# A change to a kernel

A Trainium2 kernel in Tile. Each change is traced through the code before it is run; then its result is given, and at the end why.

## The inputs

From the reference program:

~~~python
D_MODEL = 1024
BATCH = 1
SEQ = 512
DEPTH = 2
GRID_W = 64
CTX_LEN = 256
EPS = 1e-6
F32 = jnp.float32
MIX_WIDTH = D_MODEL
GROUP_W = MIX_WIDTH // 4
A_WIDTH = GROUP_W
A_HD = 64
A_HEADS = A_WIDTH // A_HD
MLP_CHUNK = 128
B_WIDTH = GROUP_W
B_HD = 64
B_HEADS = B_WIDTH // B_HD
GATE_RANK = 16
GATE_TEMP = 16.0
GLA_CHUNK = 64
C_WIDTH = GROUP_W
S5_IN = 16
S5_GROUPS = C_WIDTH // S5_IN
S5_STATE = 64
DT_MIN = 1e-3
DT_MAX = 1e-1
D_WIDTH = GROUP_W
MLA_HEADS = 4
MLA_NOPE = 64
MLA_ROPE = 32
MLA_V = D_WIDTH // MLA_HEADS
MLA_Q_RANK = 224
MLA_KV_RANK = 96
ROPE_BASE = 10000.0
Q_BLOCK = 128
D_FF = 2816
CONV_W = 3
A_COLS = 2 * A_WIDTH
B_COLS = 4 * B_WIDTH + 2 * GATE_RANK
C_COLS = C_WIDTH
D_COLS = MLA_Q_RANK + MLA_KV_RANK + MLA_ROPE
IN_COLS = A_COLS + B_COLS + C_COLS + D_COLS
SPLITS = (A_COLS, A_COLS + B_COLS, A_COLS + B_COLS + C_COLS)
kernel_name = "hybrid_headgroup_diffusion_block"
~~~

The reference program's inputs, by name, type and shape:

~~~text
x: float32 [1, 512, 1024]
c: float32 [1, 1024]
ctx: float32 [1, 256, 1024]
c_ctx: float32 [1024]
w_mod: float32 [2, 1024, 6144]
b_mod: float32 [2, 6144]
g_pre_mix: float32 [2, 1024]
g_post_mix: float32 [2, 1024]
g_pre_ffn: float32 [2, 1024]
g_post_ffn: float32 [2, 1024]
w_in: float32 [2, 1024, 2176]
sgu_norm: float32 [2, 4, 64]
sgu_w: float32 [2, 4, 128, 128]
sgu_b: float32 [2, 4, 128]
gla_w_gate: float32 [2, 2, 16, 256]
gla_b_gate: float32 [2, 2, 256]
gla_norm: float32 [2, 4, 64]
s5_a_re: float32 [2, 2, 16, 64]
s5_a_im: float32 [2, 2, 16, 64]
s5_log_dt: float32 [2, 2, 16]
s5_b_re: float32 [2, 2, 16, 64, 16]
s5_b_im: float32 [2, 2, 16, 64, 16]
s5_c_re: float32 [2, 2, 16, 16, 64]
s5_c_im: float32 [2, 2, 16, 16, 64]
s5_d: float32 [2, 16, 16]
s5_w_glu: float32 [2, 256, 256]
s5_b_glu: float32 [2, 256]
mla_q_norm: float32 [2, 224]
mla_w_uq: float32 [2, 224, 384]
mla_kv_norm: float32 [2, 96]
mla_w_ukv: float32 [2, 96, 512]
w_out: float32 [2, 1024, 1024]
ffn_w_up: float32 [2, 1024, 5632]
ffn_conv_w: float32 [2, 3, 5632]
ffn_conv_b: float32 [2, 5632]
ffn_w_down: float32 [2, 2816, 1024]
~~~

## The kernel

This version passes the check below. Parts that the changes do not touch are left out, as marked.

~~~python
from contextlib import nullcontext
from itertools import chain
from types import SimpleNamespace
import numpy as np
import concourse.bass as bass
import concourse.tile as tile
from concourse import mybir
F32 = mybir.dt.float32
F32R = mybir.dt.float32r
I32 = mybir.dt.int32
U8 = mybir.dt.uint8
AF = mybir.ActivationFunctionType
ALU = mybir.AluOpType
AX = mybir.AxisListType
PSUM = bass.MemoryType.PSUM
L = 2
D = 1024
NX, NCX = 512, 256
T = NX + NCX
KT = D // 128
FF = 2816
MFF = FF // 128
EPS = 1e-6
CHUNKS = [6, 6, 6, 4]
NCH = T // 8
KDVE = 5
PB = 3
XK, RK, KS = 4, 7, KT
AHD = 0
# ... lines 30 to 36 stand in the diff
    off, o = {}, 0
    for n, s in sizes:
        off[n] = (o, s)
        o += s
    return off, o
COLS, NCOLS = _offsets([
    ("bmod", 48), ("gpm", 8), ("gqm", 8), ("gpf", 8), ("gqf", 8),
    ("cw0", 44), ("cw1", 44), ("cw2", 44), ("cb", 44),
    ("bgate", 4), ("gnb", 2), ("gna", 2), ("bglu", 2), ("qn", 2), ("kvn", 1),
])
SM, NSM = _offsets([
    ("wsp", 512), ("bsp", 256), ("wuq", 1024), ("wukv", 512), ("wglu", 512), ("wg", 512),
    ("cx", 512), ("cy", 512), ("bre", 512), ("bim", 512), ("are", 32), ("aim", 32), ("ldt", 32),
    ("dd", 64),
])
CST, NCST = _offsets([("ident", 128), ("m2", 64), ("rope", 512), ("pk", 128)])
NC0 = 192
def w_units():
    u, o = {}, 0
    for n in WIN_U:
        c = 128 if n == "ck" else 256
        u["in", n] = (o, 8, c)
        o += 8 * c
    for j in range(4):
        u["out", j] = (o, 8, 256)
        o += 2048
    for m in range(MFF):
        u["up", m] = (o, 8, 256)
        o += 2048
    for c, n in enumerate(CHUNKS):
        for j in range(4):
            u["down", c, j] = (o, n, 256)
            o += n * 256
    return u, o
WU, NW = w_units()
TAG_BUFS = {"pg": 2, "pb2": 1, "pb1": 2, "px2": 1, "pc1": 2, "pd2": 1, "pe2": 2, "pd1": 2, "pf": 6, "pn": 2, "pn4": 1, "pm": 3}
class Net:
    def __init__(self, tc, a):
        self.tc, self.nc, self.a = tc, tc.nc, a
        self.uid = 0
        self.psd = {}
        self.gate = None
        self.uf = {}
    def pool(self, name, bufs=1, space=None, side=None):
        kw = {} if space is None else {"space": space}
        if side:
            kw["side"] = side
        return self.tc.tile_pool(name=name, bufs=bufs, reuse_waits="tile", **kw)
    def t(self, pool, shape, tag, dt=F32, bufs=None):
        self.uid += 1
        bufs = bufs or TAG_BUFS.get(tag)
        kw = {} if bufs is None else {"bufs": bufs}
        return pool.tile(list(shape), dt, tag=tag, name=f"{tag}_{self.uid}", **kw)
# ... lines 90 to 92 left out
    def load_sm(self, l, name, tile_ap, rows=(0, 128)):
        o, n = SM[name]
        self.nc.sync.dma_start(tile_ap, self.a["sm"][l, rows[0]:rows[1], o:o + n])
# ... lines 96 to 101 left out
    def rsqrt_dve(self, pool, src, n, scale, tag):
        stt, ts = self.nc.vector.scalar_tensor_tensor, self.nc.vector.tensor_scalar
        x, t, y = (self.t(pool, [128, n], tag + z) for z in "xty")
        yi = self.t(pool, [128, n], tag + "i", I32)
        ts(x[:], src, scale, EPS, op0=ALU.mult, op1=ALU.add)
        ts(yi[:], x[:].bitcast(I32), -0.5, 1597463007.0, op0=ALU.mult, op1=ALU.add)
        v = yi[:].bitcast(F32)
        for _ in range(3):
            stt(t[:], x[:], -0.5, v, op0=ALU.mult, op1=ALU.mult)
            self.nc.vector.tensor_tensor(t[:], t[:], v, op=ALU.mult)
            stt(y[:], t[:], 1.5, v, op0=ALU.add, op1=ALU.mult)
# ... lines 113 to 134 left out
    def load_w(self, l, key, i, n=1):
        o, nk, c = WU[key]
        w = nk * 128
        raw = self.t(self.wp, [128, 1024], "raw", bufs=4)
# ... lines 139 to 142 left out
        raw = self.load_w(l, key, i)
        return self.split(raw, raw.shape[1] * raw.shape[2], space)
    def h2_space(self):
        return [self.t(self.hp, [128, KT, 256], x, F32R)[:].rearrange("p k t -> p (k t)") for x in ("hh2", "hl2")]
    def split(self, src, n, space=None):
        nc = self.nc
        hi, lo = space or (self.t(self.wp, [128, 1024], x, F32R, bufs=3) for x in ("whi", "wlo"))
# ... lines 150 to 153 left out
        nc.vector.tensor_tensor(lv, src, hv.bitcast(F32), op=ALU.subtract)
# ... lines 155 to 174 left out
    def mod_tile(self, l, m, which=(0, 1), after=None, gate=None):
        raw = self.t(self.wp, [128, D], "rawm", bufs=2)
# ... lines 177 to 183 left out
    def mod_dot(self, l, wt, m, w):
        junk = self.t(self.wp, [128, D], "junk", mybir.dt.bfloat16, bufs=1)
        self.nc.vector.scalar_tensor_tensor(junk[:], wt, 1.0, self.silu[w][:], op0=ALU.mult, op1=ALU.mult,
                                            accum_out=self.modacc[l][:, w, m:m + 1])
    def mod_rows(self, pair, acc, k, halves):
        for q in range(4):
            self.nc.tensor.matmul(acc[32 * q:32 * q + 2, :], self.ct[:, k, :],
                                  halves[q // 2][:, q % 2 * 512:q % 2 * 512 + 512], start=k == 0, stop=k == KT - 1)
# ... lines 192 to 202 left out
    def mod_pair(self, pair, after):
        acc = self.t(self.psp, [128, 512], "pb1")
        self.nc.vector.memset(acc[:], 0.0)
        for k in range(KT):
            tiles = [self.t(self.cp, [128, D], f"silu{w}") if k % 2 == 0 else
                     self.t(self.wp, [128, D], "rawm", bufs=2) for w in range(2)]
# ... lines 209 to 212 left out
            yield
        row = self.t(self.wp, [128, 512], "junk", bufs=1)
# ... lines 215 to 217 left out
        yield
# ... lines 219 to 240 left out
    def square(self, pool, acc, v, x=""):
        sq = self.t(pool, [128, 2, 256], ("nsq" if acc else "nsa") + x, bufs=2 if acc and not x else 1)
# ... lines 243 to 247 left out
    def sums(self, pool, psp, ptag, width, pv, x="", acc=None):
        ps = self.t(psp, [128, width], ptag)
        if acc is None:
            for i in range(KT // 2):
# ... lines 252 to 264 left out
    def pool_copy(self, pool, pb, x=""):
        sb = self.t(pool, [128, 256], "npb" + x, bufs=1)
        self.nc.scalar.copy(sb[:], pb)
        return sb[:]
    def norms(self, l, part, g, yp, xp, pool, psp, store=None, pre=None):
        ps = self.sums(pool, psp, "pn", 512, yp, "o")
        yield
        pb = self.rstd(pool, ps, "o")
        yield
        acc = self.post_norm(l, part, g, yp, xp, pool, pb, pre)
        if store:
            store(g)
        if pre:
            ps = self.sums(pool, psp, "pn", 512, xp, acc=acc)
            yield
            pb = self.rstd(pool, ps)
            yield
            self.modulate(*pre, g, xp, pool, pb)
    def weave(self, script, units, chains):
        units = list(units)
        for s in script:
            if s != "u":
                next(chains[int(s)], None)
            elif units:
                units.pop(0)()
        for u in units:
            u()
        for c in chains:
            for _ in c:
                pass
    def modulate(self, l, part, g, pv, pool, pb, kdve=KDVE):
        nc = self.nc
        self.new_h(g)
        sb = self.pool_copy(pool, pb) if kdve < KT else None
        for k in KORDER:
            xk = pv(k // 2)[:, k % 2, :]
            u = self.t(pool, [128, 256], "nu", bufs=3)
            sh, sc = self.modc(l, part, k, g), self.modc(l, part + 1, k, g)
            hh, hl = self.hh[g][:, k, :], self.hl[g][:, k, :]
            if k >= kdve:
                w = self.t(pool, [128, 256], "nw", bufs=2)
                nc.gpsimd.tensor_tensor(u[:], xk, sb, op=ALU.mult)
                nc.scalar.activation(hh, u[:], AF.Identity, bias=sh, scale=sc)
                nc.scalar.activation(w[:], u[:], AF.Identity, bias=sh, scale=sc)
                nc.gpsimd.tensor_tensor(hl, w[:], hh.bitcast(F32), op=ALU.subtract)
            else:
                nc.vector.scalar_tensor_tensor(u[:], xk, sc, pb, op0=ALU.mult, op1=ALU.mult)
                nc.scalar.activation(hh, u[:], AF.Identity, bias=sh)
                self.hlast = nc.vector.scalar_tensor_tensor(hl, u[:], sh, hh.bitcast(F32), op0=ALU.add,
                                                            op1=ALU.subtract)
    def new_hx(self):
        self.hx = [self.t(self.hp, [128, 2, KT * 256], x, F32R) for x in ("hhx", "hlx")]
    def new_h(self, g):
        if g < 2:
            self.hh[g], self.hl[g] = (v[:, g].rearrange("p (k t) -> p k t", k=KT) for v in self.hx)
        else:
            self.hh[g] = self.t(self.hp, [128, KT, 256], f"hh{g}", F32R)
            self.hl[g] = self.t(self.hp, [128, KT, 256], f"hl{g}", F32R)
    def post_norm(self, l, part, g, yp, xp, pool, pb, squares):
        acc, seen = None, set()
        nc = self.nc
        sb = self.pool_copy(pool, pb, "o")
        for k in KORDER:
            yk, xk = yp(k // 2)[:, k % 2, :], xp(k // 2)[:, k % 2, :]
            u = self.t(pool, [128, 256], "nuo", bufs=2)
            gate = self.modc(l, part, k, g)
            if k >= KDVE:
                nc.gpsimd.tensor_tensor(u[:], yk, sb, op=ALU.mult)
                nc.scalar.activation(u[:], u[:], AF.Copy, scale=gate)
                nc.gpsimd.tensor_tensor(xk, xk, u[:], op=ALU.add)
            else:
                nc.vector.scalar_tensor_tensor(u[:], yk, gate, pb, op0=ALU.mult, op1=ALU.mult)
                nc.vector.tensor_tensor(xk, xk, u[:], op=ALU.add)
            seen.add(k)
# ... lines 339 to 361 stand in the diff
        n = 32
# ... lines 363 to 369 stand in the diff
            return small.setdefault(tag, early[:, len(small) * n:len(small) * n + n])
        are, aim, ldt = sm("are"), sm("aim"), sm("ldt")
        self.load_sm(l, "are", are[:])
# ... lines 373 to 382 stand in the diff
        for c in (6.28125, 1.93500518798828125e-3, 3.01991598100e-7):
            stt(zi[:], kk[:], -c, zi[:], op0=ALU.mult, op1=ALU.add)
        ts(zi[:], zi[:], 3.1415925, -3.1415925, op0=ALU.min, op1=ALU.max)
        nc.scalar.activation(cs[:], zi[:], AF.Abs)
# ... lines 387 to 393 stand in the diff
            return pw[:, ri, 1, 8 - j - m + 1:8 - j + 1, :]
        for d in range(2):
            dsl = slice(d * 16, (d + 1) * 16)
            nc.vector.memset(at(0, d, 0), 1.0)
            nc.vector.memset(at(1, d, 0), 0.0)
            tt(at(0, d, 1)[:, 0, :], mag[:, dsl], cs[:, dsl], op=ALU.mult)
# ... lines 400 to 418 stand in the diff
            ts(nr[:, dsl], at(0, d, 1)[:, 0, :], -1.0, None, op0=ALU.add)
            tt(t1[:, dsl], at(1, d, 1)[:, 0, :], aim[:, dsl], op=ALU.mult)
            tt(fr[:, dsl], nr[:, dsl], are[:, dsl], op=ALU.mult)
            tt(fr[:, dsl], fr[:, dsl], t1[:, dsl], op=ALU.add)
            tt(fi[:, dsl], at(1, d, 1)[:, 0, :], are[:, dsl], op=ALU.mult)
            tt(t1[:, dsl], nr[:, dsl], aim[:, dsl], op=ALU.mult)
            tt(fi[:, dsl], fi[:, dsl], t1[:, dsl], op=ALU.subtract)
        tt(dn[:], are[:], are[:], op=ALU.mult)
        tt(t1[:], aim[:], aim[:], op=ALU.mult)
        tt(dn[:], dn[:], t1[:], op=ALU.add)
        nc.vector.reciprocal(dn[:], dn[:])
        tt(fr[:], fr[:], dn[:], op=ALU.mult)
        tt(fi[:], fi[:], dn[:], op=ALU.mult)
        lo, hi = slice(0, 64), slice(64, 128)
        ev = self.s5d[l]
        def ld(nm, d, tag):
            dst = tl(tag, (128, 16, 16))
            o = SM[nm][0] + d * 256
            with self.behind(self.gate):
                nc.sync.dma_start(dst[:].rearrange("p a b -> p (a b)"), self.a["sm"][l, :, o:o + 256])
            return dst
        first = [ld(x, 1, y) for x, y in (("bre", "bx"), ("bim", "by"), ("cx", "cx"), ("cy", "cy"))]
        yield
        cp = self.t(p, [128, 4, 128], "es", bufs=1)[:, :2].rearrange("p r (m g) -> p r m g", m=8)
        for gh in range(2):
            ps_, gs = slice(gh * 64, gh * 64 + 64), slice(gh * 8, gh * 8 + 8)
            for d in range(2):
                jj = 8 if d == 0 else 0
# ... lines 447 to 462 stand in the diff
        for r in range(2):
            nc.vector.tensor_copy(lam[:, :, 0, r], cp[:, 0])
        nc.vector.tensor_copy(lam[:, :, 1, 0], cp[:, 1])
        ts(lam[:, :, 1, 1], cp[:, 1], -1.0, None, op0=ALU.mult)
        nc.sync.dma_start(self.s5d[l]["L"], lam.rearrange("p m j r c -> p (m j r c)"))
        diag = tl("dd", (128, 4, 16))
        self.load_sm(l, "dd", diag[:].rearrange("p a b -> p (a b)"))
        for d in (1, 0):
            ea, eb = (tl(x, (128, 9, 16)) for x in ("ea", "eb"))
            nc.vector.tensor_copy(ea[lo], pw[lo, 0, d])
            nc.vector.tensor_copy(ea[hi], pw[hi, 1, d])
            ts(eb[lo], pw[lo, 1, d], -1.0, None, op0=ALU.mult)
# ... lines 475 to 491 stand in the diff
            bb = tl("bb", (128, 16 * 16 + 16))
            nc.vector.memset(bb[:, 256:], 0.0)
            nc.vector.tensor_copy(bb[lo, :256], bbr[lo].rearrange("p a b -> p (a b)"))
            nc.vector.tensor_copy(bb[hi, :256], bbi[hi].rearrange("p a b -> p (a b)"))
            kp = None
            for g0 in range(0, 16, 4):
                yield
                if kp is None:
                    kp = self.t(psp, [128, 512], p1)
                gs = slice(g0, g0 + 4)
                sh = [128, 4, 9, 16]
                gt, g2 = four("gt"), four("gt2")
                def co(c):
                    return c[:, :, gs].rearrange("p j g -> p g j").unsqueeze(3).to_broadcast(sh)
                tt(gt, cx[:, gs, :].unsqueeze(2).to_broadcast(sh), co(ea), op=ALU.mult)
                tt(g2, cy[:, gs, :].unsqueeze(2).to_broadcast(sh), co(eb), op=ALU.mult)
                tt(gt, gt, g2, op=ALU.add)
                jo, ko = 1 - d, d
                nc.sync.dma_start(ev["G"][:, d, gs, :],
                                  gt[:, :, jo:jo + 8, :].rearrange("p g j o -> p g (j o)"))
                for q in range(4):
                    nc.tensor.matmul(kp[32 * q:32 * q + 32, g0 * 32:g0 * 32 + 128],
                                     bb[:, (g0 + q) * 16:(g0 + q) * 16 + 32],
                                     gt[:, q, ko:ko + 8, :].rearrange("p j o -> p (j o)"),
                                     start=True, stop=True)
                sh2 = [128, 4, 8, 16]
                et = self.t(p, sh2, "et", bufs=1)
                e2 = four("gt2", 8)
                def ce(c):
                    return c[:, d:d + 8, gs].rearrange("p j g -> p g j").unsqueeze(3).to_broadcast(sh2)
                tt(et[:], bbr[:, gs].unsqueeze(2).to_broadcast(sh2), ce(ea), op=ALU.mult)
                tt(e2, bbi[:, gs].unsqueeze(2).to_broadcast(sh2), ce(eb), op=ALU.mult)
                tt(et[:], et[:], e2, op=ALU.add)
                pe = self.t(psp, [128, 512], p1)
                for g in range(4):
                    nc.tensor.transpose(pe[:, g * 128:g * 128 + 128], et[:, g].rearrange("p s i -> p (s i)"), self.ident)
                es = self.t(p, [128, 4, 128], "es", bufs=1)
                nc.scalar.copy(es[:].rearrange("p g c -> p (g c)"), pe[:])
                nc.sync.dma_start(ev["E"][:, d, gs, :], es[:])
            nc.scalar.copy(ks[:].rearrange("p a b -> p (a b)"), kp[:])
            if d == 1:
                tt(diag[:], diag[:], ks[:, :, 112:128], op=ALU.add)
            else:
                tt(ks[:, :, 0:16], ks[:, :, 0:16], diag[:], op=ALU.add)
            o, n = ((112, 128), (0, 112))[d]
            for q in range(4):
                nc.sync.dma_start(ev["K"][q, :, :, o:o + n], ks[32 * q:32 * q + 16, :, :n])
    def mixer_c(self, l, uf, store, p, psp, p1, ctx_out):
        nc = self.nc
        tt = nc.vector.tensor_tensor
# ... lines 542 to 545 left out
        def load_e(d, gh):
            E = self.t(p, [128, 8, 128], "s5e", bufs=2)
            nc.sync.dma_start(E[:], ev["E"][:, d, gh * 8:gh * 8 + 8])
            return E
        def load_k(g0):
            TB = self.t(p, [128, 4, 128], "s5t", bufs=2)
# ... lines 552 to 639 left out
        for g0 in range(0, 16, 4):
            G = self.t(p, [128, 2, 4, 128], "s5e", bufs=2)
# ... lines 642 to 662 left out
        wg = self.t(p, [128, 2, 4, 128], "s5e", bufs=2)[:].rearrange("p a b c -> p (a b c)")[:, :512]
# ... lines 664 to 669 left out
        for m in range(2):
# ... lines 671 to 679 left out
            store(m, th)
    def mixer_b(self, l, e, gl, pg, psp, ctx_out):
        nc = self.nc
        tt, ts, stt = nc.vector.tensor_tensor, nc.vector.tensor_scalar, nc.vector.scalar_tensor_tensor
# ... lines 684 to 695 left out
        for hp in range(2):
            for h in (2 * hp, 2 * hp + 1):
# ... lines 698 to 703 left out
                ts(tmp[:, h % 2], ps[:, :T], b, 0.0, op0=ALU.add, op1=ALU.min)
# ... lines 705 to 707 left out
            for h in (2 * hp, 2 * hp + 1):
                ga, gm = gates[:, h], tmp[:, h % 2]
                tt(gm, gm, ga, op=ALU.subtract)
# ... lines 711 to 713 left out
                tt(gm[hi], gm[hi], ga[hi], op=ALU.subtract)
# ... lines 715 to 722 left out
        yield
        qd = e.q
        tmp = self.t(pg, [128, 2, T], "bsc")
        for h in range(4):
            nc.scalar.activation(tmp[:, h % 2, :tn], gates[:, h, :tn], AF.Exp, scale=1.0 / 16)
            stt(qd[:, h, :tn], qd[:, h, :tn], 0.125, tmp[:, h % 2, :tn], op0=ALU.mult, op1=ALU.mult)
        yield
# ... lines 730 to 757 left out
        for k in range(12):
# ... lines 759 to 775 left out
            sn = self.t(p, [128, 4, 64], "bst", bufs=2)
# ... lines 777 to 783 left out
        on = self.t(p, [128, 6, 4, 64], "bon")
# ... lines 785 to 802 left out
        rs = self.rsqrt_dve(p, ss[:, :4 * ni], 4 * ni, 1.0 / 64, "br")
        onv = on[:, :ni].rearrange("p i h v -> p (i h) v")
        tt(onv, onv, rs[:].unsqueeze(2).to_broadcast([128, 4 * ni, 64]), op=ALU.mult)
        yield
# ... lines 807 to 809 left out
        ts(hg[:], self.cols[l][:, o:o + 2], 0.5, None, op0=ALU.mult)
        for hp in range(2):
            th = self.t(pg, [128, 6, 4, 64], "bsc")[:].rearrange("p i h t -> p (i h t)")[:, :tn]
            nc.scalar.activation(th, rt[:, hp, :tn], AF.Tanh, scale=0.5)
            stt(rt[:, hp, :tn], th, 1.0, rt[:, hp, :tn], op0=ALU.add, op1=ALU.mult)
# ... lines 815 to 818 left out
            stt(rt[:, hp, :tn], ps[:, :tn], hg[:, hp:hp + 1], rt[:, hp, :tn], op0=ALU.mult, op1=ALU.mult)
    def mixer_a(self, l, ut, vt, wk, p, p2, ctx_out):
        nc = self.nc
        tt, stt = nc.vector.tensor_tensor, nc.vector.scalar_tensor_tensor
# ... lines 823 to 828 left out
        tm = wk[:, 768:]
        ss = self.t(p, [128, 24], "ass")
        for i in range(0, ni, 2):
            sq = tm[:, :512].rearrange("p (i c) -> p i c", i=2)
# ... lines 833 to 838 left out
        for hp in range(2):
# ... lines 840 to 845 left out
            stt(tm[:, :tn].rearrange("p (i t) -> p i t", t=128), ps[:, :tn].rearrange("p (i t) -> p i t", t=128), self.col(l, "gna", hp),
                bs[:, hp, :].unsqueeze(1).to_broadcast([128, ni, 128]), op0=ALU.mult, op1=ALU.add)
            tt(ut[:, hp, :tn], tm[:, :tn], ut[:, hp, :tn], op=ALU.mult)
    def h_slots(self, tag, dt=F32):
        v = self.t(self.hp, [128, 2, KT * 256], tag, F32R if dt == F32R else F32)
        return [v[:, j, :2 * T].rearrange("p (a t) -> p a t", a=2) for j in range(2)], v[:, 0, 2 * T:]
    def h2_slot(self, tag):
        v = self.t(self.hp, [128, KT, 256], tag, F32R)
# ... lines 854 to 859 left out
    def latent_norms(self, l, cq, ck, p, p2, p1, ctx_out):
        nc = self.nc
        ts, stt = nc.vector.tensor_scalar, nc.vector.scalar_tensor_tensor
# ... lines 863 to 876 left out
        ts(ms[:, :nq], ps[:, :nq], 1.0 / 224, None, op0=ALU.mult)
        stt(ms[:, :nq], ps[:, 12:12 + nq], 1.0 / 224, ms[:, :nq], op0=ALU.mult, op1=ALU.add)
        ts(ms[:, 6:12], ps[:, 6:12], 1.0 / 96, None, op0=ALU.mult)
        rs = self.rsqrt(p, ms[:], 12, 1.0, "dr")
        for which, srcs in ((1, [(ck, 96, "kvn", 0)]),
# ... lines 882 to 886 left out
            for src, rows, cn, cj in srcs:
                stt(src[:rows, :n], src[:rows, :n], self.col(l, cn, cj)[:rows], pb[:rows, :n],
                    op0=ALU.mult, op1=ALU.mult)
    def mixer_d(self, l, cq, ck, store, p, pg, ctx_out):
        nc = self.nc
        tt, ts, stt = nc.vector.tensor_tensor, nc.vector.tensor_scalar, nc.vector.scalar_tensor_tensor
# ... lines 893 to 927 left out
        def project(h):
# ... lines 929 to 935 left out
            tt(kl2[:64, hr], ps[:64, :T], kh2[:64, hr].bitcast(F32), op=ALU.subtract)
            if h < 2:
                nc.scalar.activation(kh2[r0, hr], kr[r0], AF.Copy)
                tt(kl2[r0, hr], kr[r0], kh2[r0, hr].bitcast(F32), op=ALU.subtract)
# ... lines 940 to 951 left out
            stt(ql2[:96, hr, :tn], f[:96, :tn], scale, qh2[:96, hr, :tn].bitcast(F32), op0=ALU.mult, op1=ALU.subtract)
        ot = {}
        def attend(h, qt):
# ... lines 955 to 961 left out
            for g in kg:
                gs = slice(g * 256, (g + 1) * 256)
                self.mm3(ps[:, g * 256 - k0:g * 256 - k0 + 256],
                         [((qh2[:96, hr, qs], ql2[:96, hr, qs]), (kh2[:96, hr, gs], kl2[:96, hr, gs]))])
            mx = self.t(p, [128, 3], "dmx", bufs=4)
            nc.vector.tensor_reduce(mx[:, 0:1], ps[:, :nk], axis=AX.X, op=ALU.max, negate=True)
            pr, pp = (self.t(self.pe, [128, T], x, bufs=PB)[:] for x in ("pr", "pt"))
# ... lines 969 to 983 left out
            return ts(ot[hp][:, qt, hr * 64:hr * 64 + 64], po, mx[:, 2:3], None, op0=ALU.mult)
# ... lines 985 to 987 left out
        def finish(hp):
# ... lines 989 to 991 left out
            for g in range(2):
                gs = slice(g * 256, g * 256 + 256)
                self.parts(g, slice(6 + hp, 7 + hp), ps[:, gs].unsqueeze(1))
            if ctx_out:
                mix = self.t(p, [128, T], "df")
                nc.scalar.copy(mix[:, NX:], ps[:, NX:T])
                store(hp, mix, NX)
        for h in range(2):
            project(h)
        yield
# ... lines 1002 to 1015 left out
    def parts(self, g, ks, src):
        self.nc.scalar.activation(self.hh[g][:, ks], src, AF.Copy)
        self.nc.vector.tensor_tensor(self.hl[g][:, ks], src, self.hh[g][:, ks].bitcast(F32), op=ALU.subtract)
# ... lines 1019 to 1029 left out
    def c_units(self, l, uf, psp, tag="pf", raw=None):
        wv = [None, None]
        def unit(half, g):
# ... lines 1033 to 1035 left out
            self.mm3(ps[:, :256], [((wv[half][0][:, k, :], wv[half][1][:, k, :]), self.hrhs(k, g)) for k in range(KT)])
# ... lines 1037 to 1039 left out
    def up_units(self, st, l, m, groups, psp):
        st.wv, st.px = [None, None], [None, None]
        def unit(half, g):
# ... lines 1043 to 1045 left out
            self.gemm_fm(st.wv[half], KT, self.hrhs, st.px[half], None, [g])
        return [lambda half=half, g=g: unit(half, g) for half in range(2) for g in groups]
    def ffn_up(self, l, m, groups, fp, psp, st=None):
# ... lines 1049 to 1055 left out
        for half in range(2):
# ... lines 1057 to 1060 left out
            self.gemm_fm(wv, KT, self.hrhs, px, pc, [g for g in groups if g not in done])
            zz.append(self.conv(l, m + half * MFF, px, pc, fp, f"z{half}"))
# ... lines 1063 to 1065 left out
        gt = self.t(fp, [128, 2, T], "g", F32R, bufs=8)
        nc.scalar.activation(gt[:, 0, :n], zg[:, :n], AF.Copy)
        nc.vector.tensor_tensor(gt[:, 1, :n], zg[:, :n], gt[:, 0, :n].bitcast(F32), op=ALU.subtract)
        return gt
    def down_units(self, l, c, gts, groups, y, psp, parts=None):
        nc = self.nc
        nk = CHUNKS[c]
        def unit(j, half):
# ... lines 1074 to 1085 left out
            for t0, tw, gg in segs:
                ps = self.t(psp, [128, 512], "pf")
                gs = slice(t0, t0 + tw)
                self.mm3(ps[:, :tw], [((wv[0][:, k, :], wv[1][:, k, :]), (gts[k][:, 0, gs], gts[k][:, 1, gs]))
# ... lines 1090 to 1095 left out
    def load_x(self, pool, src, n, bufs=8, js=range(4)):
        xs = []
        for j in js:
            x = self.t(pool, [128, 2, T], "g", bufs=bufs)
            self.nc.sync.dma_start(x[:, :, :n], src[:, 2 * j:2 * j + 2, :n])
            xs.append(x)
        return xs
    def xview(self, xs, g):
        return lambda i: xs[i][:, :, g * 256:g * 256 + 256]
    def run(self, out):
        from contextlib import ExitStack
        tc, nc, a = self.tc, self.nc, self.a
        es = ExitStack()
        cp = es.enter_context(self.pool("const"))
        self.wp = es.enter_context(self.pool("w"))
        self.hp = es.enter_context(self.pool("h"))
        dr = es.enter_context(tc.tile_pool(name="dram", bufs=1, space=bass.MemoryType.DRAM))
# ... lines 1113 to 1116 left out
        self.ct = self.t(cp, [128, KT, 2], "ct")
# ... lines 1118 to 1123 left out
        xd = self.t(dr, [128, KT, T], "dx")
        md = self.t(dr, [128, KT, T], "dmixr")
        psls, tabs = self.pool("psb", space=PSUM), self.pool("tab0", side="right")
        self.psp = psls.__enter__()
        tables = self.s5_tables(0, tabs.__enter__(), self.psp, "pb1")
        for _ in range(1 + TAB0):
            next(tables)
        with self.pool("start") as sp, self.pool("ps0", space=PSUM, side="right") as psp:
            ld = nc.sync.dma_start(self.ct[:], a["ct"])
            nc.scalar.activation(self.ct[:], self.ct[:], AF.Silu)
            xg = []
            def load_xg(g):
                x = self.t(sp, [128, KT, 256], "xg", bufs=3)
                xg.append(x)
                return nc.sync.dma_start(x[:], a["xt"][:, :, g * 256:g * 256 + 256])
            pm = self.t(psp, [128, 512], "pm")
            nc.vector.memset(pm[:], 0.0)
            self.gate = ld
            for k in range(KT):
                wm = self.t(sp, [128, 2 * D], "wm", bufs=4)
                with self.behind(self.gate):
                    self.gate = nc.sync.dma_start(wm[:], a["wmod0"][0, k])
                if k == XK:
                    with self.behind(self.gate):
                        self.gate = load_xg(0)
                if k == RK:
                    raw0 = [self.load_w(0, ("in", "c"), i) for i in range(2)]
                    self.gate = self.ld
                self.mod_rows(0, pm, k, (wm[:, :D], wm[:, D:]))
            with self.behind(self.gate):
                load_xg(1)
                self.gate = load_xg(2)
            def chain(g):
                ptag = (psp, "pn4", 512), (self.psp, "pb2", 1024)
                xv = lambda i: xg[g][:, 2 * i:2 * i + 2, :]
                ps = self.sums(sp, *ptag[g % 2], xv)
                yield
                pb = self.rstd(sp, ps, f=self.rsqrt_dve)
                yield
                self.modulate(0, 0, g, xv, sp, pb, KS)
            c = [chain(g) for g in range(3)]
            next(c[0])
            next(c[0])
            row = self.t(sp, [128, 512], "row")
            self.mod_columns(0, pm[:], row[:], self.t(psp, [128, 512], "pm"))
            self.mod_part(0, 1, bias=False)
            self.mod_part(0, 0, bias=False)
            uf = self.uf[0] = [self.t(self.wp, [128, D], "rawm", bufs=2)[:, :T] for _ in range(2)]
            units = self.c_units(0, uf, psp, "pm", raw0)
            self.weave("011uu12uu", units[0], c)
            self.weave("", units[1], [])
        xsrc = a["xt"]
        for l in range(L):
            ctx = l < L - 1
            G = (0, 1, 2) if ctx else (0, 1)
# ... lines 1179 to 1185 stand in the diff
                            m = 2 * j + half
                            wv = (self.split(self.pre.pop(0), 1024) if self.pre else
                                  self.wsplit(l, ("out", j), half))
                            for g in groups:
                                ps = self.t(psp, [128, 512], "pf")
                                self.mm3(ps[:, :256], [((wv[0][:, k, :], wv[1][:, k, :]), self.hrhs(k, g))
                                                       for k in range(KT)])
                                nc.scalar.copy(y[:, m, g * 256:g * 256 + 256], ps[:, :256])
                        return [lambda j=j, half=half: unit(j, half) for j in range(4) for half in range(2)]
                    def chain(g):
                        gs = slice(g * 256, g * 256 + 256)
# ... lines 1197 to 1203 stand in the diff
                    ups = [u for m in range(2) for u in self.up_units(up[m], l, m, up[0].done, psp)]
                    if ctx:
                        del ups[6:]
                    self.weave("", out_units((0,)), [])
                    with self.behind(self.ld):
                        xs = self.load_x(fp, xsrc, tn)
                    for g in G[2:]:
                        gs = slice(g * 256, g * 256 + 256)
                        self.new_h(g)
                        for k in range(0, KT, 2):
                            mt = self.t(fp, [128, T], f"z{k // 2 % 2}")[:, :512].rearrange("p (a t) -> p a t", a=2)
                            nc.sync.dma_start(mt, md[:, k:k + 2, gs])
                            self.parts(g, slice(k, k + 2), mt)
                    for g in G[1:]:
                        self.weave(WV[0], out_units((g,)), c[g - 1:g])
                    self.weave(WV[1] if ctx else WV[2], ups, c[-1:])
                with ExitStack() as ye:
                    te = ExitStack()
                    tables = iter(())
                    if ctx:
                        tables = self.s5_tables(1, te.enter_context(self.pool("tab1")), psp, "pn")
                    y = None
                    m = 0
                    pend = None
                    todo = []
                    if ctx:
                        self.silu_rows(psp)
                    for i in range(16) if ctx else ():
                        todo += [(l + 1, i, (0, 1)), (l + 1, 16 + 2 * i, (0,)), (l + 1, 17 + 2 * i, (0,))]
                    for c in range(4):
# ... lines 1234 to 1257 stand in the diff
                        xv = self.xview(xs, g)
# ... lines 1259 to 1265 stand in the diff
                    def parts(j):
                        if j not in kept:
                            kept[j] = self.split(self.load_w(l, ("down", pend[0], j), 0, 2), 1024,
                                                 self.h2_space() if j == 3 else None)
                        return kept[j]
                    down = [self.down_units(l, *pend, (g,), y, psp, parts) for g in G]
                    self.weave("", down[0], [])
                    if ctx:
                        uf = [self.t(self.wp, [128, D], "rawm", bufs=2)[:, :T] for _ in range(2)]
                        self.uf[l + 1] = uf
                        cu, late = self.c_units(l + 1, uf, psp)
                        self.weave(WV[4], down[1], c[:1])
                        self.weave(WV[5], down[2] + cu[:2], c[:2])
                        self.weave(WV[6], cu[2:], c[1:])
                        self.weave("", late, [])
                    else:
                        self.weave(WV[7], down[1], c)
            xsrc = xd
        es.close()
    def mixers(self, l, ctx, md, early=None):
        nc = self.nc
        G = (0, 1, 2) if ctx else (0, 1)
        G3 = (0, 1, 2)
        tn = T if ctx else NX
        mps = self.pool("mp")
        mp = mps.__enter__()
        cq = self.t(mp, [128, 2, T], "cq")
        ck = self.t(mp, [128, T], "ck")
        def fm(wv, groups):
            px = pc = None
            if 0 in groups:
                px = self.t(self.psg, [128, 512], "pg")
                self.gemm_fm(wv, KT, self.hrhs, px, None, [g for g in groups if g < 2])
            if 2 in groups:
                pc = self.t(self.psg, [128, 512], "pg")
                self.gemm_fm(wv, KT, self.hrhs, None, pc[:, :256], [2])
            return px, pc
        def half(n, i):
            return self.wsplit(l, ("in", n), i)
        def evac(dst, px, pc, rows=slice(0, 128), func=AF.Copy):
            nc.scalar.activation(dst[:, :NX], px[rows], func)
            if pc is not None:
                nc.scalar.activation(dst[:, NX:], pc[rows, :256], func)
        def tmajor(name, groups, sink):
            wvs = [half(name, q) for q in range(2)]
            for g in groups:
                ps = self.t(self.psg, [128, 512], "pg")
                for j in range(2):
                    js = slice(j * 128, j * 128 + 128)
                    self.mm3(ps[:, j * 256:j * 256 + 256],
                             [((self.hh[g][:, k, js], self.hl[g][:, k, js]),
                               (wvs[k // 4][0][:, k % 4, :], wvs[k // 4][1][:, k % 4, :])) for k in range(KT)])
                sink(g, ps)
        def store(o, k, mix, t0=0):
            nc.sync.dma_start(md[:, o + k, t0:tn], mix[:, t0:tn])
        psls, tabs, tables = early or (self.pool("psb", space=PSUM), None, None)
        if not early:
            self.psp = psls.__enter__()
        pcs = self.pool("pcp", space=PSUM, side="right")
# ... lines 1325 to 1339 left out
        def visit(n):
            for _ in range(n):
                next(rest, None)
        with self.pool("mc") as pm:
            with self.behind(self.hlast if tables else None):
                for _ in tables or ():
                    pass
            self.mixer_c(l, self.uf[l], lambda k, t: store(4, k, t), pm, pcp, "pc1", ctx)
# ... lines 1348 to 1363 left out
            for k in range(2):
                store(0, k, ut[:, k])
# ... lines 1366 to 1374 left out
            mgs = self.pool("mg", side="right")
            pg = mgs.__enter__()
            b = self.mixer_b(l, env, cq[:, 1], pg, ("pb2", "pb1"), ctx)
            next(b)
# ... lines 1379 to 1383 left out
            next(b)
# ... lines 1385 to 1388 left out
        with self.pool("mb") as env.p:
# ... lines 1390 to 1392 left out
            next(b)
# ... lines 1394 to 1396 left out
            next(b, None)
            for k in range(2):
                store(2, k, rt[:, k])
            psgs.__exit__(None, None, None)
            self.pe = None
            psds = self.pool("psd", space=PSUM, side="right")
            mds = self.pool("md", side="right")
            pd, psd = mds.__enter__(), psds.__enter__()
            self.psd = {2: [(psd, "pd2")], 1: [(psd, "pd1")]}
            d = self.mixer_d(l, cq, ck, lambda k, t, t0: store(6, k, t, t0), pd, pg, ctx)
            next(d)
        mxs.__exit__(None, None, None)
        psls.__exit__(None, None, None)
        with self.pool("pse", space=PSUM) as pse, self.pool("me") as self.pe:
            self.psd = {2: [(pse, "pe2"), (psd, "pd2"), (pse, "pe2")], 1: [(psd, "pd1")]}
            next(d, None)
# ... lines 1413 to 1422 left out
def lay_out(i):
# ... lines 1424 to 1433 left out
    out["xt"] = np.ascontiguousarray(xt.reshape(KT, 128, T).transpose(1, 0, 2))
    out["ct"] = np.ascontiguousarray(np.stack([f["c"][0], f["c_ctx"]]).reshape(2, KT, 128).transpose(2, 1, 0))
    out["wmod0"] = np.ascontiguousarray(f["w_mod"][0].reshape(KT, 128, 3, 2 * D).transpose(2, 0, 1, 3))
    out["wmod"] = np.ascontiguousarray(f["w_mod"].transpose(0, 2, 1).reshape(L, 48, 128, D))
    w = np.zeros((L, 128, NW), np.float32)
    sm = np.zeros((L, 128, NSM), np.float32)
# ... lines 1440 to 1446 left out
    for l in range(L):
# ... lines 1448 to 1476 left out
        def ps(name, v, r0=0):
            o, n = SM[name]
            v = np.asarray(v).reshape(v.shape[0], -1)
            sm[l, r0:r0 + v.shape[0], o:o + v.shape[1]] = v
# ... lines 1481 to 1494 left out
        ps("cx", dup(f["s5_c_re"][l].transpose(3, 0, 1, 2)))
        ps("cy", dup(f["s5_c_im"][l].transpose(3, 0, 1, 2)))
        ps("bre", dup(f["s5_b_re"][l].transpose(2, 0, 1, 3)))
        ps("bim", dup(f["s5_b_im"][l].transpose(2, 0, 1, 3)))
        ps("are", dup(f["s5_a_re"][l].transpose(2, 0, 1)))
        ps("aim", dup(f["s5_a_im"][l].transpose(2, 0, 1)))
        ps("ldt", np.broadcast_to(f["s5_log_dt"][l].reshape(1, 32), (128, 32)))
# ... lines 1502 to 1507 left out
    out["w"], out["sm"], out["cols"] = w, sm, cl
# ... lines 1509 to 1533 left out
def kernel(**inputs):
    import concourse.bacc as bacc
    from concourse.bass_utils import run_bass_kernel_spmd
# ... lines 1537 to 1540 left out
    out = nc.dram_tensor("out_0_dram", (128, KT, NX), F32, kind="ExternalOutput").ap()
# ... lines 1542 to 1546 left out
~~~

## The check

Each version is built for the chip and then run in the instruction-level simulator with its race detector on. The run must end, and the outputs must be finite and agree with the reference within bounds. A version can fail by a data race, a semaphore race, a deadlock, NaN or inf, wrong values, a read of memory that it has not written, or a refusal by the build. The simulator fills memory that was never written with NaN and refuses most reads of bytes that still belong to an earlier tile. Tile gives a tile its slot at its first write; tiles of one tag take their slots in the order in which the code first writes them, while other ready work may be reordered; a deadlock over slots is found when the kernel is built. The race detector takes semaphore waits and drains, with what follows from them, as order. Queue order serves between TensorE's matmuls and transposes, except in the row-tile case below; on another engine it does not order a compute instruction's write after an earlier compute instruction's read, whatever the distance. It also counts as data races, when nothing orders them, two engines on one PSUM bank and 32-partition quadrant, reads included; two matmuls from different row tiles of one tiling mode into one bank and quadrant; and two Pool instructions in which different Q7 cores both read or both write the same 16 partitions, the cores being counted from each operand's start partition. A wait on an engine's compute instruction covers its earlier compute instructions. Most reads of SBUF or PSUM bytes last written under another tensor's name are refused, padding included.

## Change 1, to the kernel above

~~~diff
--- before.py
+++ after.py
@@ -30,7 +30,7 @@
 AHO = 0
 WV = ["uu0u0u00u0", "0u0u0u0u", "0u0u0u0u", "", "0uu0u0uu0u0", "1u0u1u0u1uu1u", "0101u0u0u0", "0u0u0u0u"]
 KORDER = [0, 5, 1, 2, 6, 3, 4, 7]
-TAB0 = 2
+TAB0, TAB1 = 2, 2
 TMAJOR = ("va", "vb")
 WIN_U = ["cq", "q", "k", "vb", "r", "c", "ck", "ua", "va"]
 def _offsets(sizes):
@@ -339,23 +339,23 @@
             if squares and k ^ 1 in seen:
                 acc = self.square(pool, acc, xp(k // 2))
         return acc
-    def exact_exp(self, p, out, x, n):
+    def exact_exp(self, p, out, x, n, work):
         nc = self.nc
         k = self.t(p, [128, n], "ek")
         r = self.t(p, [128, n], "er")
-        q = self.t(p, [128, n], "eq")
-        ki = self.t(p, [128, n], "eki", I32)
+        q, ki = (v[:] for v in work)
+        ki = ki.bitcast(I32)
         ts, stt = nc.vector.tensor_scalar, nc.vector.scalar_tensor_tensor
         ts(r[:], x, -87.0, 88.0, op0=ALU.max, op1=ALU.min)
         ts(k[:], r[:], 1.4426950408889634, 12582912.0, op0=ALU.mult, op1=ALU.add)
         ts(k[:], k[:], -12582912.0, None, op0=ALU.add)
         stt(r[:], k[:], -0.693359375, r[:], op0=ALU.mult, op1=ALU.add)
         stt(r[:], k[:], 2.12194440e-4, r[:], op0=ALU.mult, op1=ALU.add)
-        ts(q[:], r[:], 1.0 / 5040, None, op0=ALU.mult)
+        ts(q, r[:], 1.0 / 5040, None, op0=ALU.mult)
         for c in (1.0 / 720, 1.0 / 120, 1.0 / 24, 1.0 / 6, 0.5, 1.0):
-            stt(q[:], q[:], c, r[:], op0=ALU.add, op1=ALU.mult)
-        ts(ki[:], k[:], 127.0, 8388608.0, op0=ALU.add, op1=ALU.mult)
-        stt(out, q[:], 1.0, ki[:].bitcast(F32), op0=ALU.add, op1=ALU.mult)
+            stt(q, q, c, r[:], op0=ALU.add, op1=ALU.mult)
+        ts(ki, k[:], 127.0, 8388608.0, op0=ALU.add, op1=ALU.mult)
+        stt(out, q, 1.0, ki.bitcast(F32), op0=ALU.add, op1=ALU.mult)
     def s5_tables(self, l, p, psp, p1):
         nc, tc = self.nc, self.tc
         tt, ts, stt = nc.vector.tensor_tensor, nc.vector.tensor_scalar, nc.vector.scalar_tensor_tensor
@@ -363,7 +363,7 @@
         def tl(tag, shape=(128, n)):
             return self.t(p, shape, tag)
         def four(tag, j=9):
-            return self.t(p, [128, 4, 9, 16], tag, bufs=2 if tag == "gt" else 1)[:, :, :j]
+            return self.t(p, [128, 4, 9, 16], tag, bufs=2 if tag == "gt" and l == 0 else 1)[:, :, :j]
         early = tl("ks", (128, 4, 128))[:].rearrange("p a b -> p (a b)")
         small = {}
         def sm(tag):
@@ -373,10 +373,13 @@
         self.load_sm(l, "aim", aim[:])
         self.load_sm(l, "ldt", ldt[:])
         dt, mag, zr, zi = sm("dt"), sm("mag"), sm("zr"), sm("zi")
-        self.exact_exp(p, dt[:], ldt[:], n)
+        work = sm("eq"), sm("eki")
+        self.exact_exp(p, dt[:], ldt[:], n, work)
         tt(zr[:], are[:], dt[:], op=ALU.mult)
         tt(zi[:], aim[:], dt[:], op=ALU.mult)
-        self.exact_exp(p, mag[:], zr[:], n)
+        self.exact_exp(p, mag[:], zr[:], n, work)
+        if l:
+            yield
         kk, sn, cs = sm("kk"), sm("sn"), sm("cs")
         ts(kk[:], zi[:], 0.15915494309189535, 12582912.0, op0=ALU.mult, op1=ALU.add)
         ts(kk[:], kk[:], -12582912.0, None, op0=ALU.add)
@@ -387,7 +390,10 @@
         ts(cs[:], cs[:], -1.0, 1.5707963267948966, op0=ALU.mult, op1=ALU.add)
         nc.scalar.activation(sn[:], zi[:], AF.Sin)
         nc.scalar.activation(cs[:], cs[:], AF.Sin)
+        if l:
+            yield
         pw = tl("pw", (128, 2, 2, 9, 16))
+        ptmp = early[:, 14 * n:].rearrange("p (m g) -> p m g", g=16)
         def at(ri, d, j, m=1):
             if d == 0:
                 return pw[:, ri, 0, j:j + m, :]
@@ -400,19 +406,21 @@
             tt(at(1, d, 1)[:, 0, :], mag[:, dsl], sn[:, dsl], op=ALU.mult)
             m = 1
             while m < 8:
-                tm = tl("ptmp", (128, m, 16))
+                tm = ptmp[:, :m]
                 br = at(0, d, m).to_broadcast([128, m, 16])
                 bi = at(1, d, m).to_broadcast([128, m, 16])
                 sr, si = at(0, d, 1, m), at(1, d, 1, m)
                 qr, qi = at(0, d, m + 1, m), at(1, d, m + 1, m)
                 tt(qr, sr, br, op=ALU.mult)
-                tt(tm[:], si, bi, op=ALU.mult)
-                tt(qr, qr, tm[:], op=ALU.subtract)
+                tt(tm, si, bi, op=ALU.mult)
+                tt(qr, qr, tm, op=ALU.subtract)
                 tt(qi, sr, bi, op=ALU.mult)
-                tt(tm[:], si, br, op=ALU.mult)
-                tt(qi, qi, tm[:], op=ALU.add)
+                tt(tm, si, br, op=ALU.mult)
+                tt(qi, qi, tm, op=ALU.add)
                 m *= 2
-        fr, fi, dn, t1 = tl("ek"), tl("er"), tl("eq"), sm("kk")
+        if l:
+            yield
+        fr, fi, dn, t1 = tl("ek"), tl("er"), sm("eq"), sm("kk")
         nr = sm("zr")
         for d in range(2):
             dsl = slice(d * 16, (d + 1) * 16)
@@ -447,16 +455,16 @@
                 nc.vector.tensor_copy(cp[ps_, :, 0, d * 8:d * 8 + 8], pw[ps_, :, d, jj, gs])
         m = 1
         while m < 8:
-            tm = tl("ptmp", (128, m, 16))
+            tm = ptmp[:, :m]
             br, bi = (cp[:, ri, m - 1:m, :].to_broadcast([128, m, 16]) for ri in range(2))
             sr, si = cp[:, 0, :m], cp[:, 1, :m]
             qr, qi = cp[:, 0, m:2 * m], cp[:, 1, m:2 * m]
             tt(qr, sr, br, op=ALU.mult)
-            tt(tm[:], si, bi, op=ALU.mult)
-            tt(qr, qr, tm[:], op=ALU.subtract)
+            tt(tm, si, bi, op=ALU.mult)
+            tt(qr, qr, tm, op=ALU.subtract)
             tt(qi, sr, bi, op=ALU.mult)
-            tt(tm[:], si, br, op=ALU.mult)
-            tt(qi, qi, tm[:], op=ALU.add)
+            tt(tm, si, br, op=ALU.mult)
+            tt(qi, qi, tm, op=ALU.add)
             m *= 2
         lam = tl("ks", (128, 4, 128))[:].rearrange("p a b -> p (a b)").rearrange(
             "p (m j r c) -> p m j r c", m=8, j=2, r=2)
@@ -475,17 +483,19 @@
             nc.vector.tensor_copy(eb[hi], pw[hi, 0, d])
             bre, bim, cx, cy = first if d else [ld(x, 0, y) for x, y in (
                 ("bre", "bx"), ("bim", "by"), ("cx", "cx"), ("cy", "cy"))]
-            bbr, bbi = (tl(x, (128, 16, 16)) for x in ("bbr", "bbi"))
+            if l:
+                yield
+            bbr, bbi = (bre, bim) if l else (tl(x, (128, 16, 16)) for x in ("bbr", "bbi"))
             frb = fr[:, d * 16:d * 16 + 16].unsqueeze(2).to_broadcast([128, 16, 16])
             fib = fi[:, d * 16:d * 16 + 16].unsqueeze(2).to_broadcast([128, 16, 16])
-            b1 = self.t(p, [128, 4, 9, 16], "gt2", bufs=1)[:].rearrange("p a b c -> p (a b c)")[:, :256].rearrange(
-                "p (a b) -> p a b", b=16)
+            bw = four("gt2").rearrange("p a b c -> p (a b c)")
+            b1, b2 = (bw[:, o:o + 256].rearrange("p (a b) -> p a b", b=16) for o in (0, 256))
+            tt(b1, bim[:], fib, op=ALU.mult)
+            tt(b2, bre[:], fib, op=ALU.mult)
             tt(bbr[:], bre[:], frb, op=ALU.mult)
-            tt(b1, bim[:], fib, op=ALU.mult)
             tt(bbr[:], bbr[:], b1, op=ALU.subtract)
-            tt(bbi[:], bre[:], fib, op=ALU.mult)
-            tt(b1, bim[:], frb, op=ALU.mult)
-            tt(bbi[:], bbi[:], b1, op=ALU.add)
+            tt(bbi[:], bim[:], frb, op=ALU.mult)
+            tt(bbi[:], bbi[:], b2, op=ALU.add)
             ts(cx[hi], cx[hi], -1.0, None, op0=ALU.mult)
             ts(cy[hi], cy[hi], -1.0, None, op0=ALU.mult)
             ks = tl("ks", (128, 4, 128))
@@ -1179,7 +1189,7 @@
             tn = T if ctx else NX
             self.mixers(l, ctx, md, (psls, tabs, tables) if l == 0 else None)
             with self.pool("f") as fp, self.pool("psf", space=PSUM) as psp:
-                with self.pool("y1") as yp:
+                with self.pool("n1") as np_, self.pool("y1") as yp:
                     y = self.t(yp, [128, KT, T], "y")
                     def out_units(groups):
                         def unit(j, half):
@@ -1197,7 +1207,7 @@
                         def store(g):
                             for j in range(4):
                                 nc.sync.dma_start(xd[:, 2 * j:2 * j + 2, gs], xs[j][:, :, gs])
-                        yield from self.norms(l, 2, g, lambda i: y[:, 2 * i:2 * i + 2, gs], self.xview(xs, g), fp,
+                        yield from self.norms(l, 2, g, lambda i: y[:, 2 * i:2 * i + 2, gs], self.xview(xs, g), np_,
                                               psp, store, (l, 3))
                     c = [chain(g) for g in G]
                     up = [SimpleNamespace(done=(0, 1) if ctx else (0,)) for _ in range(2)]
@@ -1234,24 +1244,24 @@
                         gts = []
                         for i in range(CHUNKS[c]):
                             gts.append(self.ffn_up(l, m, G, fp, psp, up[m] if m < 2 else None))
-                            if c == 0:
-                                for _ in range(2):
-                                    next(tables, None)
-                            for _ in range(1 if c == 0 else -(-len(todo) // (20 - m)) if m < 20 else len(todo)):
+                            if m >= TAB1:
+                                next(tables, None)
+                            for _ in range(1 if m < 13 else -(-len(todo) // (20 - m)) if m < 20 else len(todo)):
                                 if todo:
                                     self.mod_tile(*todo.pop(0), after=self.last)
                             m += 1
                             if i == 0 and pend:
                                 if y is None:
-                                    for _ in tables:
-                                        pass
-                                    te.close()
-                                    y = self.t(ye.enter_context(self.pool("y2")), [128, KT, T], "y")
+                                    y = self.t(ye.enter_context(self.pool("y2", side="right")), [128, KT, T], "y")
                                 self.weave("", self.down_units(l, *pend, G, y, psp), [])
                         pend = (c, gts)
                     if ctx:
                         for p in range(6):
                             self.mod_part(l + 1, p, which=(0, 1) if p < 2 else (0,))
+                    for _ in tables:
+                        pass
+                    te.close()
+                    np_ = ye.enter_context(self.pool("n2"))
                     xs = self.load_x(fp, xd, tn)
                     def chain(g):
                         gs = slice(g * 256, g * 256 + 256)
@@ -1259,7 +1269,7 @@
                         def store(g):
                             for j in range(4):
                                 nc.sync.dma_start((xd if ctx else out)[:, 2 * j:2 * j + 2, gs], xs[j][:, :, gs])
-                        return self.norms(l, 5, g, lambda i: y[:, 2 * i:2 * i + 2, gs], xv, fp, psp, store,
+                        return self.norms(l, 5, g, lambda i: y[:, 2 * i:2 * i + 2, gs], xv, np_, psp, store,
                                           (l + 1, 0) if ctx else None)
                     c = [chain(g) for g in G]
                     kept = {}
~~~

### Trace

1. The hunks in order.
- `TAB1 = 2` is added.
- `exact_exp` takes `q` and `ki` from `work`; tags "eq" and "eki" leave the pool.
- `four("gt")` has one slot when l = 1.
- `work = sm("eq"), sm("eki")` are slices of `early` (tag "ks"); a yield is added for l = 1.
- A second yield; `ptmp` becomes `early[:, 14*n:]`.
- The power loop uses `ptmp[:, :m]`; a third yield; `dn` becomes `sm("eq")`.
- The `cp` loop uses `ptmp`.
- A yield inside the `d` loop; `bbr, bbi` alias `bre, bim` for l = 1; `b1`, `b2` share one "gt2" tile; the products are reordered.
- First norms move from `fp` to a new pool "n1".
- One `next(tables)` per m ≥ 2; new `mod_tile` pacing; "y2" opens on the right while "tab1" is open; tables drain after the loop; pool "n2".
- Second norms use "n2".

2. Do the slices of `early` collide? It has 512 columns and n = 32. Allocation order is are 0, aim 1, ldt 2, dt 3, mag 4, zr 5, zi 6, eq 7, eki 8, kk 9, sn 10, cs 11. Later `sm("eq")`, `sm("kk")`, `sm("zr")` return existing slices through `setdefault`. The highest column is 383. `ptmp` covers 448 to 511, 64 columns, shape (4, 16). Both loops run m = 1, 2, 4, so `ptmp[:, :4]` just fits. The slices are disjoint.

3. Is every new slice written before it is read? `ts(q, r[:], 1.0 / 5040, ...)` writes q first, and `ts(ki, k[:], 127.0, ...)` writes ki before `ki.bitcast(F32)` is read. `tt(tm, si, bi)` precedes each read of tm. `tt(dn[:], are[:], are[:])` comes after both `exact_exp` calls. The int32 view is an SBUF destination with 4-byte elements at byte 8·32·4 = 1024, aligned. All are accesses to one tile, which Tile orders.

4. Does tag "ks" deadlock? `lam` needs the slot of `early`. The last accesses to `early` are now the `tm` operations of the `cp` loop; `lam` is first written by `tensor_copy(lam[:, :, 0, r], cp[:, 0])` after that loop. `fr` and `fi` stay in tiles "ek" and "er", so nothing reads `early` after `lam`. No cycle forms.

5. Is the in-place complex product right? With l = 1: b1 = bim·fi and b2 = bre·fi are taken first. Then bre ← bre·fr − b1, and bim ← bim·fr + b2, with bim untouched until that line. That equals the old bbr = bre·fr − bim·fi and bbi = bre·fi + bim·fr. `four("gt2")` with j = 9 is the whole 576-column tile; b1 is 0–255, b2 is 256–511. The last read of b2 precedes the first write of `g2`. For l = 1, "bx" and "by" now live until the last `et` product of d = 1; the d = 0 loads are written after that in the code, and nothing in d = 1 waits on them.

6. One slot for "gt" at l = 1. Trip g0 = 0 writes gt; the DMA to `ev["G"]` and four matmuls read it. Trip g0 = 4 writes the next gt after those readers release the slot, and g0 = 12 likewise. Every reader is written before the next writer, and none depends on it.

7. The schedule of `tables` for l = 1. There are 3 new yields, 1 after `first`, and 5 per d: 14 yields, so the 15th call ends the generator. Calls run from m = 2: m = 2, 3, 4 end at the new yields, m = 5 loads `first`, m = 6 reaches the d = 1 yield, m = 7 to 10 the four g0 yields, m = 11 finishes d = 1, m = 12 to 15 stop at the d = 0 yields, and m = 16 finishes. The drain after the loop finds nothing. For l = 0 the yields are unchanged, and for the last layer `tables` is empty.

8. PSUM tag "pn", 2 slots. `kp` (d = 1) is first written at m = 8 and read by `nc.scalar.copy(ks..., kp[:])` at m = 11; `pe` cycles through the other slot and is copied out in the same trip. For d = 0, `kp` lives from m = 13 to 16. A third "pn" user would need a slot meanwhile. The printed line of `down_units` uses "pf", and `mod_dot` uses no PSUM. `silu_rows` comes before the loop, `mod_part` and the norms after. A transient user would also take turns with `pe`. No bank is added.

9. Pacing of `todo`, 48 entries. m = 0 to 12 pop 13, leaving 35. m = 13: ceil(35/7) = 5, leaving 30; m = 14: 30/6 = 5; the same through m = 19: 5/1 = 5, leaving 0. The expression parses as `1 if m < 13 else (... if m < 20 else len(todo))`. All tiles are issued before `mod_part`.

10. Pool order. "tab1" opens on the default side above "f". "y2" now opens while "tab1" is open, but with `side="right"`, so `te.close()` pops the top of the default side. "n2" then opens there. `ye` closes "n2", then "y2". `mixers` already opens right-side pools among default ones and closes them independently. The generator makes no tile from "tab1" after m = 16. `y` is written by chunk 0 of `down_units`; those lines are left out, and its first use stays at c = 1, i = 0.

11. SBUF space. "y2" is 8·768·4 = 24576 bytes. "tab1" per partition: ks 2048, ek and er 256, pw 2304, bx/by/cx/cy 4096, es 2048, dd 256, ea and eb 1152, gt 2304, gt2 2304, bb 1088, et 2048: about 19.9 KB. Before, "tab1" and "y2" were never live together, while the norm tags sat in "f". Those are nsq 2×2048, nsa 2048, nsao 2048, nsqo 2048, npb 1024, npbo 1024, nu 3072, nw 2048, nuo 2048: about 19.4 KB if all are used, plus the scratch of `rstd`, whose lines are left out. The old peak was base + norms + y. The new peaks are base + n1 + y1, base + tab1 + y2 and base + n2 + y2. The first and third are close to the old one; the second swaps norms for tables of nearly the same size. The base (const, w, h, f) cannot be summed from the printed lines, so the margin is unknown, but growth is near zero.

12. Do norm tiles outlive their pools? "n1" encloses "y1", and `weave` drains each chain before the block ends. `chain` in the first block reads `np_` while it still names "n1". In the second block `np_` is rebound before `chain(g)` is called. "n2" reuses the bytes of "tab1" under new names; `square`, `pool_copy` and `u` are written before they are read, and the pools carry `reuse_waits="tile"`. The `cu`, `late` units use `wp` and `psp`, which remain open.

13. Weighing. No step reaches a fault. The open risk is a build refusal for space at m ≥ 6 of layer 0, where "tab1" and "y2" are live together; step 11 shows it offset by the norm tags leaving "f". The riskiest new access is the in-place `tt(bbr[:], bre[:], frb)` for l = 1, closed by `tt(b2, bre[:], fib, op=ALU.mult)` standing before it. The forecast is a pass.

Verdict before the run: it passes the check (chance of passing: 80 in 100).

### Result

The version passed the check. It also gave the right result on a Trainium2 chip.

## Why change 1 passed

A near version deadlocked:

~~~text
DeadlockException: Deadlock detected!
Tile bb_1063_7352 (needed by I-7353, InstMemset from kernel.py::502) is waiting for a slot of tag 'bb' of pool 'tab1' (bufs=1); all of that tag's slots are held by bb_929_6312.
Tile cx_1058_7337 (needed by I-7338, InstDMACopy from kernel.py::446) is waiting for a slot of tag 'cx' of pool 'tab1' (bufs=1); all of that tag's slots are held by cx_905_6126.
Tile cy_1059_7339 (needed by I-7340, InstDMACopy from kernel.py::446) is waiting for a slot of tag 'cy' of pool 'tab1' (bufs=1); all of that tag's slots are held by cy_906_6128.
[cut]
~~~

From that version to this one:

~~~diff
--- before.py
+++ after.py
@@ -484,16 +484,17 @@
             bre, bim, cx, cy = first if d else [ld(x, 0, y) for x, y in (
                 ("bre", "bx"), ("bim", "by"), ("cx", "cx"), ("cy", "cy"))]
-            bbw = four("gt").rearrange("p a b c -> p (a b c)")
-            bbr, bbi = (bbw[:, o:o + 256].rearrange("p (a b) -> p a b", b=16) for o in (0, 256))
+            if l:
+                yield
+            bbr, bbi = (bre, bim) if l else (tl(x, (128, 16, 16)) for x in ("bbr", "bbi"))
             frb = fr[:, d * 16:d * 16 + 16].unsqueeze(2).to_broadcast([128, 16, 16])
             fib = fi[:, d * 16:d * 16 + 16].unsqueeze(2).to_broadcast([128, 16, 16])
-            b1 = self.t(p, [128, 4, 9, 16], "gt2", bufs=1)[:].rearrange("p a b c -> p (a b c)")[:, :256].rearrange(
-                "p (a b) -> p a b", b=16)
-            tt(bbr, bre[:], frb, op=ALU.mult)
+            bw = four("gt2").rearrange("p a b c -> p (a b c)")
+            b1, b2 = (bw[:, o:o + 256].rearrange("p (a b) -> p a b", b=16) for o in (0, 256))
             tt(b1, bim[:], fib, op=ALU.mult)
-            tt(bbr, bbr, b1, op=ALU.subtract)
-            tt(bbi, bre[:], fib, op=ALU.mult)
-            tt(b1, bim[:], frb, op=ALU.mult)
-            tt(bbi, bbi, b1, op=ALU.add)
+            tt(b2, bre[:], fib, op=ALU.mult)
+            tt(bbr[:], bre[:], frb, op=ALU.mult)
+            tt(bbr[:], bbr[:], b1, op=ALU.subtract)
+            tt(bbi[:], bim[:], frb, op=ALU.mult)
+            tt(bbi[:], bbi[:], b2, op=ALU.add)
             ts(cx[hi], cx[hi], -1.0, None, op0=ALU.mult)
             ts(cy[hi], cy[hi], -1.0, None, op0=ALU.mult)
~~~

The weakest place is `four`, which gives tag "gt" one slot when l = 1. That holds only if the last access of each "gt" tile does not depend on the next "gt" tile's first write. Tile's rule is that a slot is taken at the first write and freed after the last access.

The near version put `bbr`, `bbi` in `bbw = four("gt")`. In trip g0 = 0, `tt(gt, cx...)` needs that slot, but `bbw` stays held until `tt(e2, bbi[:, gs]...)` has run. `e2` needs the single "gt2" slot, held by `g2` until `tt(gt, gt, g2, op=ALU.add)`, which needs `gt`. The cycle is closed. With two slots at l = 0 it does not form, which fits the message naming 'tab1'.

The printed waiters on 'bb', 'cx' and 'cy' are likely the d = 0 tiles behind d = 1 tiles whose readers are stuck; the message is cut and names no "gt" pair. The build gave no program, so nothing reached a chip.

`bbr, bbi = (bre, bim) if l else ...` removes the long-lived "gt" holder. Computing `b1` and `b2` before `bre` and `bim` are overwritten keeps the product right.

The trace in hindsight. Steps 5 and 6 decided it: at l = 1 `bbr`, `bbi` live in "bx", "by", so each "gt" tile is read only within its trip. Step 13 ranked the in-place product as riskiest; the near run points to the "gt" slot. Step 11 has the old peak wrong: it was not base + norms + y, since the old "tab1" came to 24768 bytes by the same count (19904 plus a second "gt" slot 2304, "bbr" and "bbi" 2048, "eq" and "eki" 256, "ptmp" 256), 192 more than the 24576 of `y`. Recounts agree: 14 yields, 48 `todo` entries, 19904 and 19456 bytes. The build settles the space doubt of step 11 and the "pn" slots of step 8. Step 8 rested on left-out PSUM tags in `ffn_up`, step 10 on `down_units`, step 11 on an unsummed base, step 12 on `square`."}

To carry over. When a tag drops to one slot or scratch is moved into an existing tag, list every tile of that tag and check that its last access does not depend on the next tile's first write, whether directly or, as here, through another one-slot tag.
